# A change to a kernel

A Trainium2 kernel in raw Bass for eight cores. Each change is traced through the code before it is run; then its result is given, and at the end why.

## The inputs

From the reference program:

~~~python
D_MODEL = 1024
BATCH = 8
SEQ = 2048
DEPTH = 1
DEC_BATCH = 128
DEC_SEQ = 1
GLA_HEADS = 4
GLA_DK = 128
GLA_DV = 256
GLA_RANK = 16
GLA_TAU = 16.0
HGRN_HEADS = 8
HGRN_EXPAND = 128
HGRN_DV = 128
CHUNK = 64
DEEPNORM_ALPHA = (2.0 * DEPTH) ** 0.25
DEEPNORM_BETA = (8.0 * DEPTH) ** -0.25
NORM_EPS = 1e-5
GLA_K = GLA_HEADS * GLA_DK
GLA_V = GLA_HEADS * GLA_DV
HGRN_K = HGRN_HEADS * HGRN_EXPAND
HGRN_V = HGRN_HEADS * HGRN_DV
SPLITS = (GLA_K, GLA_K, GLA_V, GLA_V, GLA_RANK, HGRN_K, HGRN_K, HGRN_V, HGRN_V, D_MODEL, D_MODEL)
IN_DIM = int(sum(SPLITS))
SPLIT_POINTS = [int(s) for s in np.cumsum(SPLITS)[:-1]]
def setup_inputs(seed: int = 0) -> dict:
    key = jax.random.key(seed)
    ks = jax.random.split(key, 16)
    f32 = jnp.float32
    nrm = lambda k, shape, s: (jax.random.normal(k, shape, f32) * s)
    return {
        "x_prompt": nrm(ks[0], (BATCH, SEQ, D_MODEL), 1.0),
        "x_sample": nrm(ks[1], (DEC_BATCH, DEC_SEQ, D_MODEL), 1.0),
        "state_gla": nrm(ks[2], (DEPTH, DEC_BATCH, GLA_HEADS, GLA_DK, GLA_DV), 1.0),
        "state_hgrn": nrm(ks[3], (DEPTH, DEC_BATCH, HGRN_HEADS, HGRN_EXPAND, HGRN_DV), 0.5),
        "w_in": nrm(ks[4], (DEPTH, D_MODEL, IN_DIM), D_MODEL ** -0.5),
        "w_gate_lr": nrm(ks[5], (DEPTH, GLA_RANK, GLA_K), GLA_RANK ** -0.5),
        "b_gate_lr": nrm(ks[6], (DEPTH, GLA_K), 0.1),
        "gla_norm_g": 1.0 + nrm(ks[7], (DEPTH, GLA_HEADS, GLA_DV), 0.02),
        "w_br_gla": nrm(ks[8], (DEPTH, GLA_V, D_MODEL), DEEPNORM_BETA * GLA_V ** -0.5),
        "hgrn_lb_param": nrm(ks[9], (DEPTH + 1, HGRN_K), 0.1),
        "hgrn_norm_g": 1.0 + nrm(ks[10], (DEPTH, HGRN_HEADS, HGRN_DV), 0.02),
        "w_br_hgrn": nrm(ks[11], (DEPTH, HGRN_V, D_MODEL), DEEPNORM_BETA * HGRN_V ** -0.5),
        "w_out": nrm(ks[12], (DEPTH, D_MODEL, D_MODEL), DEEPNORM_BETA * D_MODEL ** -0.5),
        "ln_g": 1.0 + nrm(ks[13], (DEPTH, D_MODEL), 0.02),
        "ln_b": nrm(ks[14], (DEPTH, D_MODEL), 0.02),
    }
~~~

## The kernel

This version passes the check below. Parts that the changes do not touch are left out, as marked.

~~~python
import numpy as np
import concourse.bass as bass
import concourse.mybir as mybir
from concourse.bass_utils import run_bass_kernel_spmd
F32 = mybir.dt.float32
BF16 = mybir.dt.bfloat16
AF = mybir.ActivationFunctionType
ALU = mybir.AluOpType
NCORES = 8
D = 1024
T = 2048
NS = 16
TT = T + NS
NBLK = 4
BLK = 512
# ... lines 16 to 24 left out
QSC = 128.0 ** -0.5
# ... lines 26 to 31 left out
    def up(self, *tag, by=1):
        self.n += by
        self.events[tag] = self.n
        return by
    def at(self, *tag):
        return 1 if self.known is None else self.known[tag]
# ... lines 38 to 40 left out
        self.gla = self.u < 4
        self.nh = 1 if self.gla else 2
# ... lines 43 to 51 left out
    def i(self, h):
        return self.s % 2 if self.gla else h
# ... lines 54 to 60 left out
    def alloc(self, name, shape, dtype):
        size = 2 if dtype == BF16 else 4
        for s in shape[1:]:
            size *= s
        size = (size + 63) // 64 * 64
        assert self.cur + size <= self.top, (name, self.cur, size, self.top)
        t = self.nc.alloc_sbuf_tensor_at(name, list(shape), dtype, offset=self.cur)
        self.cur += size
        return t
def build_program(known):
# ... lines 71 to 91 left out
    R = nc.alloc_psum_tensor("R", [128, 2048], F32)
    O = nc.alloc_psum_tensor("O", [128, 1024], F32)
    X = nc.alloc_psum_tensor("X", [128, 1024], F32)
    sb = SBAlloc(nc)
# ... lines 96 to 99 left out
    ident_b = sb.alloc("identb", [128, 128], BF16)
    U4 = sb.alloc("U4", [128, 4, 128], BF16)
# ... lines 102 to 113 left out
    one_t = sb.alloc("one_t", [128, 1], F32)
    eps2 = sb.alloc("eps2", [128, 1], F32)
    warm = sb.alloc("warm", [128, 64], F32)
# ... lines 117 to 129 left out
    sq = [sb.alloc(f"sq{i}", [128, 512], F32) for i in range(2)]
    g = [sb.alloc(f"g{i}", [128, 512], F32) for i in range(2)]
    region3 = sb.cur
    sb.cur = region
    wga = sb.alloc("wga", [128, 8, 16], BF16)
    wlr = sb.alloc("wlr", [16, 512], BF16)
    gaT = sb.alloc("gaT", [16, TT], BF16)
    assert sb.cur <= region2 + 4096
# ... lines 138 to 144 stand in the diff
    G = [sb.alloc(f"G{i}", [128, 2, 512], F32) for i in range(2)]
    P = sb.alloc("P", [128, 4, 256], F32)
# ... lines 147 to 156 left out
    sb.cur = region
# ... lines 158 to 171 left out
    sb.cur = (nc.sbuf_base + 63) // 64 * 64 + 8 * TT * 2 + 16 * TT * 2
    xt = [sb.alloc(f"xt{i}", [128, D], F32) for i in range(8)]
    sigs = {}
    def sig(name):
        sigs[name] = Sig(nc, name, known)
        return sigs[name]
    steps = [Step(s) for s in range(32)]
# ... lines 179 to 184 left out
    ld_c = sig("ld_c")
    ld_lbp, ld_wga, ld_wlr, ld_gc = sig("ld_lbp"), sig("ld_wga"), sig("ld_wlr"), sig("ld_gc")
    ld_x = [sig(f"ld_x{b}") for b in range(5)]
    ld_x0 = [sig(f"ld_x0_{j}") for j in range(4)]
    ld_w = [[sig(f"ld_w{i}_{j}") for j in range(4)] for i in range(2)]
    ld_S0 = [sig(f"ld_S0{i}") for i in range(2)]
# ... lines 191 to 196 stand in the diff
    st_y = [sig(f"st_y{i}") for i in range(8)]
    const_pool, const_dve, lb_act = sig("const_pool"), sig("const_dve"), sig("lb_act")
    fill_done, mm1_done, u_done = sig("fill_done"), sig("mm1_done"), sig("u_done")
    o_done, ssq_done, smp_done = sig("o_done"), sig("ssq_done"), sig("smp_done")
    f1_done, f2_done = sig("f1_done"), sig("f2_done")
# ... lines 202 to 208 stand in the diff
    mrg_dve, z_dve, ln_dve = sig("mrg_dve"), sig("z_dve"), sig("ln_dve")
    ebl_pool, qe_pool, conv_pool = sig("ebl_pool"), sig("qe_pool"), sig("conv_pool")
    t1_pool, s0b_pool, fin_pool = sig("t1_pool"), sig("s0b_pool"), sig("fin_pool")
    mt_pool, y_pool = sig("mt_pool"), sig("y_pool")
    ring = []
    bank_of = {}
    def group_step(k):
        return 4 * (k // 4) + 2 + k % 4
    def sp_program(e):
        e.dma_start(out=fin[:, 128:256], in_=wga_d).then_inc(ld_wga.s, ld_wga.up(by=16))
        e.dma_start(out=P[0:16, 0:2, :].rearrange("p c t -> p (c t)"), in_=wlr_d).then_inc(ld_wlr.s, ld_wlr.up(by=16))
        e.dma_start(out=negb[:], in_=bgl_d).then_inc(ld_c.s, ld_c.up(by=16))
# ... lines 221 to 235 stand in the diff
                u = k // 4
                e.wait_ge(fin_pool.s, fin_pool.at(u, 0 if u < 4 else 1))
                e.dma_start(out=pf_d[u], in_=fin[:]).then_inc(st_fin.s, st_fin.up(u, by=16))
            if k + 2 < 32:
                e.wait_ge(st_S0[sl].s, st_S0[sl].at(k))
                e.wait_ge(s0b_pool.s, s0b_pool.at(k))
                sp_load(e, k + 2)
# ... lines 243 to 248 left out
        e.dma_start(out=lng[:], in_=lng_d).then_inc(ld_lng.s, ld_lng.up(by=16))
        e.dma_start(out=lnb[:], in_=lnb_d).then_inc(ld_lnb.s, ld_lnb.up(by=16))
# ... lines 251 to 256 left out
        for ti in range(ntile):
# ... lines 258 to 261 left out
            e.wait_ge(y_pool.s, y_pool.at(ti))
            e.dma_start(out=y_d[r0:r0 + m, :], in_=xt[ti % 8][0:m, :]).then_inc(
# ... lines 264 to 269 stand in the diff
    def sp_rows(e, k):
        u, r = k // 4, 4 * (k % 4)
        p = u % 2
        nk = 128 if u < 4 else 256
        if k > 0:
            e.wait_ge(smp_done.s, smp_done.at("out", k - 1, 1))
        e.wait_ge(s_dve.s, s_dve.at("kt", u))
        e.dma_start(out=krow[:, :, 0:nk], in_=s_kt[p][r:r + 4, 0:nk]).then_inc(ld_kr.s, ld_kr.up(k, by=16))
        e.dma_start(out=vrow[:], in_=s_v[p][r:r + 4, :]).then_inc(ld_vr.s, ld_vr.up(k, by=16))
# ... lines 279 to 285 left out
    def pool_program(e):
# ... lines 287 to 301 left out
        e.affine_select(out=U4[:], in_=U4[:], pattern=[[0, 4], [1, 128]], compare_op=ALU.is_ge, fill=0.0,
                        base=0, channel_multiplier=-1).then_inc(const_pool.s, const_pool.up("U4"))
        e.wait_ge(const_pool.s, const_pool.at("m1"))
        e.memset(msk[:, :, 0:1], 0.0).then_inc(const_pool.s, const_pool.up("msk"))
        for b in range(1, 4):
            e.dma_start(out=xT[:, :, b * BLK:(b + 1) * BLK],
                        in_=xb_d[b].rearrange("p (c t) -> p c t", c=8)).then_inc(ld_x[b].s, ld_x[b].up(by=16))
        pool_ebl(e, steps[0], 0)
        for s in range(NSTEP + 1):
            st = steps[s] if s < NSTEP else None
            p = steps[s - 1] if s > 0 else None
            if st is not None and st.u < 7:
                for j in ((0, 1), (2,), (3,), ())[st.b]:
                    if j < (3 if st.u + 1 < 4 else 4):
                        if st.u > 0:
                            e.wait_ge(fill_done.s, fill_done.at("v", 4 * st.u - 1, 1))
                        pool_weights(e, st.u + 1, j)
            elif st is not None and st.b < 2:
                e.wait_ge(fill_done.s, fill_done.at("v", 27, 1))
                pool_fw(e, st.b)
            elif st is None:
# ... lines 323 to 328 stand in the diff
            if st is not None and st.gla:
                if s + 1 < 16:
# ... lines 331 to 355 stand in the diff
                mt_pool.s, mt_pool.up(k))
            if k in last_of and items[k][0] < 4:
# ... lines 358 to 372 left out
    def pool_t1(e, p):
        for j in range(2):
            e.wait_ge(rstd_act.s, rstd_act.at(p.s, "r"))
            e.tensor_tensor(G[p.w2][:, j, :], G[p.w2][:, j, :], rst[:, 0 if p.gla else j, :], op=ALU.mult).then_inc(
                t1_pool.s, t1_pool.up(p.s, j))
# ... lines 378 to 385 left out
    def pool_ebl(e, st, h):
        e.wait_ge(gate_act.s, gate_act.at(st.s, h, "E"))
        e.tensor_copy(EbL[st.s % 4][h][:], Eb[st.i(h)][:, :, 127]).then_inc(ebl_pool.s, ebl_pool.up(st.s, h))
# ... lines 389 to 402 left out
    def pool_samples(e, s):
        for k in range(32):
            if group_step(k) == s:
                pool_copy(e, k)
# ... lines 407 to 411 left out
    def pe_bank(e, key, reader, *tag):
        n = len(ring)
        if n >= 4:
            before, before_tag = ring[n - 4]
            e.wait_ge(before.s, before.at(*before_tag))
# ... lines 417 to 433 stand in the diff
        bank = pe_bank(e, ("ga", 0), ga_act, 0)
        e.wait_ge(const_dve.s, const_dve.at("wga"))
        for c in range(8):
            if c % 2 == 0:
                e.wait_ge(ld_x0[c // 2].s, ld_x0[c // 2].at())
            mm = e.matmul(bank[0:16, :], lhsT=wga[:, c, :], rhs=xT[:, c, 0:BLK], start=(c == 0), stop=(c == 7))
            if c % 2 == 1 and c < 7:
                pe_zeros(e, 8)
        mm.then_inc(fill_done.s, fill_done.up("ga", 0))
        e.wait_ge(const_dve.s, const_dve.at("wlr"))
# ... lines 444 to 450 stand in the diff
            if st.gla:
                pe_gla(e, st, p)
# ... lines 453 to 460 left out
    def pe_gla(e, st, p):
# ... lines 462 to 488 left out
        if p is not None:
            pe_output(e, p, 0)
        pe_v(e, st, 1)
        pe_late(e, s)
        if p is not None:
            pe_ssq(e, p)
    def pe_hgrn(e, st, p):
        s = st.s
# ... lines 497 to 518 stand in the diff
        n = BLK if b < 4 else NS
        bank = pe_bank(e, ("ga", b), ga_act, b)
        for c in range(8):
            mm = e.matmul(bank[0:16, 0:n], lhsT=wga[:, c, :], rhs=xT[:, c, b * BLK:b * BLK + n], start=(c == 0),
                          stop=(c == 7))
        mm.then_inc(fill_done.s, fill_done.up("ga", b))
    def pe_a(e, st):
        bank = pe_bank(e, ("a", st.s), gate_act, st.s, 0, "x")
        e.wait_ge(ga_act.s, ga_act.at(st.b))
        e.matmul(bank, lhsT=wlr[:, st.u * 128:(st.u + 1) * 128], rhs=gaT[:, st.t0:st.t0 + BLK], start=True,
                 stop=True).then_inc(fill_done.s, fill_done.up("a", st.s))
# ... lines 530 to 532 left out
    def pe_fm(e, st, name, h):
        if name == "f":
            base, width, reader, tag = st.wf, 256, gate_act, (st.s, h, "tanh")
        elif name == "r":
            base, width, reader, tag = st.wr, 256, silu_act, (st.s, "r", h)
        elif name == "k":
            base, width, reader, tag = st.wk, 128, ke_dve, (st.s, 0)
        elif st.gla:
            base, width, reader, tag = st.wq, 128, qe_dve, (st.s, 0)
        else:
            base, width, reader, tag = st.wq, 256, silu_act, (st.s, "q", h)
        if h == 0 and name != "k":
            pe_wait_weights(e, st, base)
        bank = pe_bank(e, (name, st.s, h), reader, *tag)
        for c in range(8):
            col = base + c * width + h * 128
            mm = e.matmul(bank, lhsT=wu[st.slot][:, col:col + 128], rhs=xT[:, c, st.t0:st.t0 + BLK], start=(c == 0),
                          stop=(c == 7))
        mm.then_inc(fill_done.s, fill_done.up(name, st.s, h))
    def pe_v(e, st, i):
        if i == 0:
            pe_wait_weights(e, st, st.wv)
        bank = pe_bank(e, ("v", st.s, i), v_dve, st.s, i)
        for j in range(2):
            for c in range(8):
                t0 = st.t0 + (2 * i + j) * 128
                mm = e.matmul(bank[:, j * 256:(j + 1) * 256], lhsT=xT[:, c, t0:t0 + 128],
                              rhs=wu[st.slot][:, st.wv + c * 256:st.wv + (c + 1) * 256], start=(c == 0), stop=(c == 7))
        mm.then_inc(fill_done.s, fill_done.up("v", st.s, i))
    def pe_mm1(e, p, h):
        i = p.i(h)
        e.wait_ge(ke_dve.s, ke_dve.at(p.s, h))
        if p.gla:
# ... lines 566 to 579 stand in the diff
                e.wait_ge(rstd_act.s, rstd_act.at(p.s - 1, "ln"))
        for c in range(4):
            x0 = c * 256 if p.gla else h * 512 + c * 128
            e.matmul(X[:, x0:x0 + p.dv], lhsT=kd[i][:, c, :], rhs=vbf[p.w2][:, c, vs], start=True, stop=True).then_inc(
                u_done.s, u_done.up(p.s, h, c))
    def pe_output(e, p, h):
        i = p.i(h)
        e.wait_ge(mask_dve.s, mask_dve.at(p.s, h))
        for j in (range(2) if p.gla else (h,)):
            e.wait_ge(conv_pool.s, conv_pool.at(p.s, j))
            if p.s > 0:
                e.wait_ge(on_dve.s, on_dve.at(p.s - 1, j))
            for c in range(4):
                out = O[:, j * 512 + c * 128:j * 512 + (c + 1) * 128]
                first = p.b == 0 and c == 0
                mm = e.matmul(out, lhsT=vbf[p.w2][:, c, j * 128:(j + 1) * 128], rhs=ATb[i][:, c, :], start=True,
                              stop=first)
# ... lines 597 to 603 stand in the diff
        if p.gla:
            e.matmul(X[:, 0:512], lhsT=ones_g[:], rhs=sqr[:, 0, :], start=True, stop=False)
            mm = e.matmul(X[:, 0:512], lhsT=ones_g[:], rhs=sqr[:, 1, :], start=False, stop=True)
        else:
            e.matmul(X[:, 0:512], lhsT=ones_h[:], rhs=sqr[:, 0, :], start=True, stop=True)
            e.wait_ge(sq_act.s, sq_act.at(p.s, 1))
            mm = e.matmul(X[:, 512:1024], lhsT=ones_h[:], rhs=sqr[:, 1, :], start=True, stop=True)
        mm.then_inc(ssq_done.s, ssq_done.up(p.s))
    def pe_early(e, s):
        for k in range(32):
            if group_step(k) == s - 1:
                pe_readout(e, k)
    def pe_mid(e, s):
        st = steps[s]
        for k in range(32):
            if group_step(k) == s:
                pe_outer(e, k)
        if st.b == 0:
            pe_sample(e, st.u)
    def pe_late(e, s):
        if s % 4 == 1:
            pe_keys(e, s // 4)
        if s % 4 == 2 and s >= 6:
            pe_sample_ssq(e, (s - 6) // 4)
    def pe_sample(e, u):
        st = steps[4 * u]
        bank = pe_bank(e, ("smp", u), s_dve, "v", u)
        w = wu[st.slot]
        if st.gla:
# ... lines 633 to 648 left out
        for c in range(8):
            mm = e.matmul(bank[0:NS, 256:512], lhsT=xT[:, c, T:TT], rhs=w[:, st.wv + c * 256:st.wv + (c + 1) * 256],
                          start=(c == 0), stop=(c == 7))
        mm.then_inc(smp_done.s, smp_done.up("p", u))
    def pe_keys(e, u):
        p = u % 2
        e.wait_ge(s_dve.s, s_dve.at("kb", u))
        bank = pe_bank(e, ("kt", u), s_dve, "kt", u)
# ... lines 657 to 677 left out
    def pe_readout(e, k):
        u = k // 4
        p = u % 2
        e.wait_ge(s0b_pool.s, s0b_pool.at(k))
        bank = pe_bank(e, ("ro", k), so_dve, k)
        for n in range(4):
            for j in range(2):
                q = 4 * (k % 4) + n
                mm = e.matmul(bank[:, j * 4 + n:j * 4 + n + 1], lhsT=S0b[:, n, j * 128:(j + 1) * 128],
                              rhs=s_qb[p][:, 0 if u < 4 else j, q:q + 1], start=True, stop=True)
        mm.then_inc(smp_done.s, smp_done.up("ro", k))
    def pe_sample_ssq(e, u):
        e.wait_ge(s_act.s, s_act.at("sq", u))
        bank = pe_bank(e, ("ssq", u), s_act, "ln", u)
        if u < 4:
            e.matmul(bank[:, 0:NS], lhsT=ones_g[:], rhs=s_sq[:, 0, :], start=True, stop=False)
            mm = e.matmul(bank[:, 0:NS], lhsT=ones_g[:], rhs=s_sq[:, 1, :], start=False, stop=True)
        else:
            mm = e.matmul(bank[:, 0:2 * NS], lhsT=ones_h[:], rhs=s_sq[:].rearrange("p j t -> p (j t)"), start=True,
                          stop=True)
        mm.then_inc(smp_done.s, smp_done.up("ssq", u))
    def pe_merge(e):
        p = steps[31]
        for k, (dc, b) in enumerate(items):
            t0, n = tb[b], tb[b + 1] - tb[b]
            if b == 0:
                e.wait_ge(ld_fw[dc % 4].s, ld_fw[dc % 4].at(dc))
            for i in range(4):
# ... lines 706 to 714 stand in the diff
                elif k == 2 and i == 0:
                    pe_ssq(e, p)
                    pe_readout(e, 30)
                    pe_outer(e, 31)
                elif k == 3 and i == 0:
                    pe_readout(e, 31)
                elif k == 4 and i == 0:
                    pe_sample_ssq(e, 7)
                w0 = (dc % 2) * 4096 + i * 1024
                w = wu[(dc % 4) // 2]
                if i < 2:
                    bank = pe_bank(e, ("mg", k, i), th_act, k, i)
                else:
                    bank = pe_bank(e, ("mg", k, i), mrg_dve, k, i - 2)
                    if k == 6 and i == 2:
                        e.wait_ge(on_dve.s, on_dve.at(31, 1))
                    elif k == 8 and i == 2:
                        e.wait_ge(son_dve.s, son_dve.at(7, 1))
                for c in range(8):
# ... lines 734 to 737 left out
                    mm = e.matmul(bank[:, 0:n], lhsT=w[:, w0 + c * 128:w0 + (c + 1) * 128], rhs=rhs, start=(c == 0),
                                  stop=(c == 7))
                mm.then_inc(f1_done.s, f1_done.up(k, i))
    def pe_final(e):
        e.wait_ge(ld_wo.s, ld_wo.at())
        for ti in range(ntile):
            r0 = ti * 128
            m = min(128, TT - r0)
            bank = (O, X)[ti % 2]
# ... lines 747 to 749 left out
            for hh in range(2):
                for c in range(8):
                    mm = e.matmul(bank[0:m, hh * 512:(hh + 1) * 512], lhsT=mT[:, c, r0:r0 + m],
                                  rhs=wo[:, c, hh * 512:(hh + 1) * 512], start=(c == 0), stop=(c == 7))
            mm.then_inc(f2_done.s, f2_done.up(ti))
    def act_program(e):
# ... lines 756 to 762 left out
        for s in range(NSTEP):
            st = steps[s]
            p = steps[s - 1] if s > 0 else None
            if st.gla:
# ... lines 767 to 773 left out
                e.activation(out=warm[:, 2 * s:2 * s + 1], in_=one_t[:], func=AF.Exp).then_inc(warm_act.s, warm_act.up(s, "exp"))
# ... lines 775 to 778 left out
                elif p is not None:
                    act_squares(e, p)
                if p is not None:
                    act_rstd(e, p)
                act_sample_second(e, s)
            else:
                for h in range(2):
                    e.wait_ge(fill_done.s, fill_done.at("f", s, h))
                    if s > 16:
# ... lines 788 to 811 stand in the diff
                    e.activation(out=Eb[h][:].rearrange("p c t -> p (c t)"), in_=g[h][:], func=AF.Exp).then_inc(
# ... lines 813 to 821 stand in the diff
            x = xt[ti % 8]
            r = rs2[ti % 4]
            e.wait_ge(ln_dve.s, ln_dve.at(ti, "mean"))
            if ti > 0:
                e.wait_ge(norm_act.s, norm_act.at(ti - 1, "sq"))
            e.activation(out=sqj[0:m, :], in_=x[0:m, :], func=AF.Square, bias=nm[ti % 4][0:m, :],
                         accum_out=vs2[ti % 4][0:m, :]).then_inc(norm_act.s, norm_act.up(ti, "sq"))
            e.wait_ge(norm_act.s, norm_act.at(ti, "sq"))
# ... lines 830 to 848 left out
    def act_silu_r(e, st, j):
        e.wait_ge(fill_done.s, fill_done.at("r", st.s, j))
        if st.s >= 2:
            e.wait_ge(on_dve.s, on_dve.at(st.s - 2, j))
        e.activation(out=G[st.w2][:, j, :], in_=bank_of["r", st.s, j], func=AF.Silu).then_inc(
            silu_act.s, silu_act.up(st.s, "r", j))
# ... lines 855 to 874 left out
    def act_squares(e, p):
        e.wait_ge(o_done.s, o_done.at(p.s, 1))
        e.activation(out=sqr[:].rearrange("p j t -> p (j t)"), in_=O[:], func=AF.Square).then_inc(
            sq_act.s, sq_act.up(p.s, 0))
    def act_square(e, p, h):
        e.wait_ge(o_done.s, o_done.at(p.s, h))
        e.activation(out=sqr[:, h, :], in_=O[:, h * 512:(h + 1) * 512], func=AF.Square).then_inc(
            sq_act.s, sq_act.up(p.s, h))
    def act_rstd(e, p):
        n = 512 if p.gla else 1024
        r = rst[:].rearrange("p j t -> p (j t)")[:, 0:n]
        e.wait_ge(ssq_done.s, ssq_done.at(p.s))
        if p.s > 0:
            e.wait_ge(t1_pool.s, t1_pool.at(p.s - 1, 1))
        e.activation(out=r, in_=X[:, 0:n], func=AF.Ln, scale=1.0, bias=eps_t[:]).then_inc(
            rstd_act.s, rstd_act.up(p.s, "ln"))
        e.wait_ge(rstd_act.s, rstd_act.at(p.s, "ln"))
        e.activation(out=r, in_=r, func=AF.Exp, scale=-0.5).then_inc(rstd_act.s, rstd_act.up(p.s, "r"))
    def act_sample_first(e, s):
        if s % 4 == 1:
            u = s // 4
            raw = sraw[u % 2]
            e.wait_ge(s_dve.s, s_dve.at("raw", u))
            if u < 4:
                e.activation(out=raw[:, 0:32], in_=raw[:, 0:32], func=AF.Silu).then_inc(s_act.s, s_act.up("silu", u))
            else:
                e.activation(out=raw[:, 0:32], in_=raw[:, 0:32], func=AF.Tanh, scale=-0.5).then_inc(
                    s_act.s, s_act.up("tanh", u))
                e.activation(out=raw[:, 32:96], in_=raw[:, 32:96], func=AF.Silu).then_inc(
                    s_act.s, s_act.up("silu", u))
        if s % 4 == 2 and s >= 6:
            act_sample_square(e, (s - 6) // 4)
# ... lines 907 to 909 left out
    def act_sample_second(e, s):
        if s % 4 == 1:
            u = s // 4
            raw, ee = sraw[u % 2], s_e[u % 2]
            if u < 4:
# ... lines 915 to 917 left out
                e.activation(out=ee[:, 0, :], in_=ee[:, 0, :], func=AF.Ln, scale=1.0, bias=one_t[:]).then_inc(
# ... lines 919 to 922 left out
            else:
                e.wait_ge(s_act.s, s_act.at("tanh", u))
                for h in range(2):
                    hd = 2 * (u - 4) + h
                    e.activation(out=ee[:, h, :], in_=raw[:, h * NS:(h + 1) * NS], func=AF.Ln,
                                 scale=nc1[:, hd:hd + 1], bias=c2[:, hd:hd + 1]).then_inc(
# ... lines 929 to 936 stand in the diff
        if u > 0:
            e.wait_ge(s_dve.s, s_dve.at("t", u - 1))
        e.activation(out=s_rs[:, 0:n, :].rearrange("p j t -> p (j t)"), in_=bank_of["ssq", u][:, 0:n * NS],
                     func=AF.Ln, scale=1.0, bias=eps_t[:]).then_inc(s_act.s, s_act.up("ln", u))
        e.wait_ge(s_act.s, s_act.at("ln", u))
        e.activation(out=s_rs[:, 0:n, :], in_=s_rs[:, 0:n, :], func=AF.Exp, scale=-0.5).then_inc(
            s_act.s, s_act.up("r", u))
    def act_merge(e):
# ... lines 945 to 950 stand in the diff
                e.wait_ge(f1_done.s, f1_done.at(k, i))
                if i == 0 and k >= 2:
                    e.wait_ge(mrg_dve.s, mrg_dve.at(k - 2, 0))
                elif i == 1 and k >= 2:
                    e.wait_ge(mt_pool.s, mt_pool.at(k - 2))
                e.activation(out=(tha, thb)[i][k % 2][:, 0:n], in_=bank_of["mg", k, i][:, 0:n], func=AF.Tanh,
                             scale=0.5).then_inc(th_act.s, th_act.up(k, i))
# ... lines 958 to 966 stand in the diff
        e.memset(eps_t[:], EPS).then_inc(const_dve.s, const_dve.up("eps"))
        e.memset(one_t[:], 1.0).then_inc(const_dve.s, const_dve.up("one"))
        e.memset(eps2[:], EPS / (ALPHA * ALPHA)).then_inc(const_dve.s, const_dve.up("eps2"))
        e.memset(ATb[0][:], 0.0).then_inc(const_dve.s, const_dve.up("zero"))
        e.wait_ge(ld_wga.s, ld_wga.at())
        e.tensor_copy(wga[:].rearrange("p c t -> p (c t)"), fin[:, 128:256]).then_inc(const_dve.s, const_dve.up("wga"))
        e.wait_ge(ld_wlr.s, ld_wlr.at())
        e.tensor_copy(wlr[:], P[0:16, 0:2, :].rearrange("p c t -> p (c t)")).then_inc(
            const_dve.s, const_dve.up("wlr"))
        e.wait_ge(ld_c.s, ld_c.at())
        e.tensor_scalar(negb[:], negb[:], -1.0, None, op0=ALU.mult).then_inc(const_dve.s, const_dve.up("negb"))
# ... lines 978 to 981 left out
        e.tensor_tensor(c2[:], lbp[:, 0:8], lbp[:, 8:16], op=ALU.subtract).then_inc(
            const_dve.s, const_dve.up("lbdiff"))
        e.wait_ge(lb_act.s, lb_act.at("th"))
        e.tensor_scalar(c1[:], c0[:], -0.25, 0.25, op0=ALU.mult, op1=ALU.add).then_inc(
            const_dve.s, const_dve.up("c1"))
        e.tensor_scalar(nc1[:], c0[:], 0.25, -0.25, op0=ALU.mult, op1=ALU.add).then_inc(
            const_dve.s, const_dve.up("nc1"))
        e.tensor_scalar(c2[:], c0[:], 0.25, 0.75, op0=ALU.mult, op1=ALU.add).then_inc(
# ... lines 990 to 999 stand in the diff
        for s in range(NSTEP):
            st = steps[s]
            p = steps[s - 1] if s > 0 else None
            pp = steps[s - 2] if s > 1 else None
# ... lines 1004 to 1011 left out
            if st.gla:
# ... lines 1013 to 1019 left out
                dve_mid(e, s)
                if 0 < s and s + 1 < 16:
                    dve_scan(e, steps[s + 1], 0)
                dve_small(e, s)
                dve_v(e, st, 0)
# ... lines 1025 to 1070 stand in the diff
        for c in range(4):
            x0 = c * 256 if p.gla else h * 512 + c * 128
            add = X[:, x0:x0 + p.dv]
            e.wait_ge(u_done.s, u_done.at(p.s, h, c // 2 * 2 + 1 if p.gla else 3))
            if c == 0 and p.b == 0:
                e.tensor_copy(P[:, 0, vs], add).then_inc(st_dve.s, st_dve.up(p.s, h, 0))
                continue
            if c > 0:
                e.wait_ge(st_dve.s, st_dve.at(p.s, h, c - 1))
                decay = EbL[p.s % 4][h][:, c - 1:c]
            else:
                e.wait_ge(st_dve.s, st_dve.at(p.s - 1, h, 3))
# ... lines 1083 to 1085 left out
    def dve_scan(e, st, h):
        i = st.i(h)
        e.wait_ge(gate_act.s, gate_act.at(st.s, h, "ln"))
        e.tensor_tensor_scan(g[i][:], msk[:].rearrange("p c t -> p (c t)"), g[i][:], 0.0, op0=ALU.mult,
                             op1=ALU.add).then_inc(scan_dve.s, scan_dve.up(st.s, h))
    def dve_v(e, st, i):
        e.wait_ge(fill_done.s, fill_done.at("v", st.s, i))
        e.tensor_copy(vbf[st.w2][:, 2 * i:2 * i + 2, :].rearrange("p c t -> p (c t)"),
                      bank_of["v", st.s, i]).then_inc(v_dve.s, v_dve.up(st.s, i))
    def dve_on(e, p, j):
        vc = p.vc0 + j
        e.wait_ge(t1_pool.s, t1_pool.at(p.s, j))
        e.scalar_tensor_tensor(onT[:, vc, p.t0:p.t0 + BLK], O[:, j * 512:(j + 1) * 512], gcol[:, vc:vc + 1],
                               G[p.w2][:, j, :], op0=ALU.mult, op1=ALU.mult).then_inc(on_dve.s, on_dve.up(p.s, j))
# ... lines 1100 to 1103 left out
    def dve_mid(e, s):
        for k in range(32):
            if group_step(k) == s:
                dve_update(e, k)
        if s % 4 == 0:
            u = s // 4
            raw = sraw[u % 2]
            n = 80 if u < 4 else 96
            e.wait_ge(smp_done.s, smp_done.at("p", u))
# ... lines 1113 to 1118 stand in the diff
        raw, kb, qb = sraw[u % 2], s_kb[u % 2], s_qb[u % 2]
        if u < 4:
            e.wait_ge(s_dve.s, s_dve.at("raw", u))
            e.tensor_scalar(qb[:, 0, :], raw[:, 48:64], QSC, None, op0=ALU.mult).then_inc(
                s_dve.s, s_dve.up("qb", u))
            e.tensor_copy(kb[:, 0, :], raw[:, 64:80]).then_inc(s_dve.s, s_dve.up("kb", u))
        else:
            e.wait_ge(s_act.s, s_act.at("silu", u))
            e.tensor_copy(qb[:].rearrange("p j t -> p (j t)"), raw[:, 32:64]).then_inc(s_dve.s, s_dve.up("qb", u))
            for h in range(2):
                hd = 2 * (u - 4) + h
                e.tensor_scalar(kb[:, h, :], raw[:, h * NS:(h + 1) * NS], c1[:, hd:hd + 1], c1[:, hd:hd + 1],
                                op0=ALU.mult, op1=ALU.add).then_inc(
                    s_dve.s, s_dve.up("kb", u) if h == 1 else s_dve.up("kb0", u))
    def dve_late(e, s):
        if s % 4 != 1:
            return
        u = s // 4
        nk = 128 if u < 4 else 256
        e.wait_ge(smp_done.s, smp_done.at("kt", u))
        e.tensor_copy(s_kt[u % 2][:, 0:nk], bank_of["kt", u][0:NS, 0:nk]).then_inc(s_dve.s, s_dve.up("kt", u))
# ... lines 1140 to 1157 left out
    def dve_readout(e, k):
        u = k // 4
        r = 4 * (k % 4)
        e.wait_ge(smp_done.s, smp_done.at("ro", k))
        e.tensor_copy(so[u % 2][:, :, r:r + 4],
                      bank_of["ro", k][:, 0:8].rearrange("p (j n) -> p j n", n=4)).then_inc(so_dve.s, so_dve.up(k))
    def dve_sample_on(e, u):
# ... lines 1165 to 1170 left out
        for j in range(2):
            sl = slice(r0 + j * NS, r0 + (j + 1) * NS)
            e.tensor_tensor(s_t[:, j, :], raw[:, sl], s_rs[:, 0 if u < 4 else j, :], op=ALU.mult).then_inc(
                s_dve.s, s_dve.up("t", u) if j == 1 else s_dve.up("t0", u))
        e.wait_ge(s_dve.s, s_dve.at("t", u))
        for j in range(2):
            e.scalar_tensor_tensor(onT[:, vc0 + j, T:TT], o[:, j, :], gcol[:, vc0 + j:vc0 + j + 1], s_t[:, j, :],
                                   op0=ALU.mult, op1=ALU.mult).then_inc(son_dve.s, son_dve.up(u, j))
    def dve_merge(e):
# ... lines 1180 to 1200 stand in the diff
            if k >= 2:
                e.wait_ge(mt_pool.s, mt_pool.at(k - 2))
            e.scalar_tensor_tensor(m1[k % 2][:, 0:n], tha[k % 2][:, 0:n], 1.0, bank_of["mg", k, 2][:, 0:n], op0=ALU.add,
                                   op1=ALU.mult).then_inc(mrg_dve.s, mrg_dve.up(k, 0))
            e.wait_ge(f1_done.s, f1_done.at(k, 3))
            e.wait_ge(th_act.s, th_act.at(k, 1))
            e.scalar_tensor_tensor(thb[k % 2][:, 0:n], thb[k % 2][:, 0:n], 1.0, bank_of["mg", k, 3][:, 0:n], op0=ALU.add,
                                   op1=ALU.mult).then_inc(mrg_dve.s, mrg_dve.up(k, 1))
# ... lines 1209 to 1314 left out
~~~

## The check

Each version is built for the chip and then run in the instruction-level simulator with its race detector on. The run must end, and the outputs must be finite and agree with the reference within bounds. A version can fail by a data race, a semaphore race, a deadlock, NaN or inf, wrong values, a read of memory that it has not written, or a refusal by the build. The simulator fills memory that was never written with NaN and refuses most reads of bytes that still belong to an earlier tile. The race detector takes semaphore waits and drains, with what follows from them, as order. Queue order serves between TensorE's matmuls and transposes, except in the row-tile case below; on another engine it does not order a compute instruction's write after an earlier compute instruction's read, whatever the distance. It also counts as data races, when nothing orders them, two engines on one PSUM bank and 32-partition quadrant, reads included; two matmuls from different row tiles of one tiling mode into one bank and quadrant; and two Pool instructions in which different Q7 cores both read or both write the same 16 partitions, the cores being counted from each operand's start partition. A wait on an engine's compute instruction covers its earlier compute instructions. Most reads of SBUF or PSUM bytes last written under another tensor's name are refused, padding included.

## Change 1, to the kernel above

~~~diff
--- before.py
+++ after.py
@@ -138,7 +138,7 @@
     sb.cur = region3
     Eb = [sb.alloc(f"Eb{i}", [128, 4, 128], F32) for i in range(2)]
     keT = [sb.alloc(f"keT{i}", [128, 4, 128], BF16) for i in range(2)]
-    QI = [sb.alloc(f"QI{i}", [128, 4, 256], BF16) for i in range(2)]
+    QI = [sb.alloc(f"QI{i}", [128, 4, 128], BF16) for i in range(2)]
     ATb = [sb.alloc(f"ATb{i}", [128, 4, 128], BF16) for i in range(2)]
     kd = [sb.alloc(f"kd{i}", [128, 4, 128], BF16) for i in range(2)]
     vbf = [sb.alloc(f"vbf{i}", [128, 4, 256], BF16) for i in range(2)]
@@ -191,6 +191,7 @@
     st_S0 = [sig(f"st_S0{i}") for i in range(2)]
     ld_kr, ld_vr = sig("ld_kr"), sig("ld_vr")
     st_fin = sig("st_fin")
+    kd_dma = [sig(f"kd_dma{i}") for i in range(2)]
     ld_fw = [sig(f"ld_fw{i}") for i in range(4)]
     ld_wo, ld_lng, ld_lnb = sig("ld_wo"), sig("ld_lng"), sig("ld_lnb")
     ld_xt = [sig(f"ld_xt{i}") for i in range(8)]
@@ -202,7 +203,7 @@
     ga_act, silu_act, gate_act = sig("ga_act"), sig("silu_act"), sig("gate_act")
     sq_act, rstd_act, s_act = sig("sq_act"), sig("rstd_act"), sig("s_act")
     th_act, norm_act, warm_act = sig("th_act"), sig("norm_act"), sig("warm_act")
-    mask_dve, kd_dve, st_dve = sig("mask_dve"), sig("kd_dve"), sig("st_dve")
+    mask_dve, st_dve = sig("mask_dve"), sig("st_dve")
     v_dve, scan_dve, ke_dve = sig("v_dve"), sig("scan_dve"), sig("ke_dve")
     qe_dve, on_dve, s_dve = sig("qe_dve"), sig("on_dve"), sig("s_dve")
     s0_dve, so_dve, son_dve = sig("s0_dve"), sig("so_dve"), sig("son_dve")
@@ -221,15 +222,26 @@
         e.dma_start(out=fin[:, 0:128], in_=xs_d).then_inc(ld_x[4].s, ld_x[4].up(by=16))
         e.dma_start(out=lbp[:], in_=lbp_d).then_inc(ld_lbp.s, ld_lbp.up(by=16))
         e.dma_start(out=gcol[:], in_=ng_d).then_inc(ld_gc.s, ld_gc.up(by=16))
-        e.wait_ge(fill_done.s, fill_done.at("k", 1, 0))
-        for k in range(2):
-            sp_load(e, k)
-        sp_rows(e, 0)
-        for k in range(32):
+        for s in range(34):
+            if s < 16:
+                sp_keys(e, steps[s], 0)
+            elif s < 32 and s % 4 != 1:
+                for h in range(2):
+                    sp_keys(e, steps[s], h)
+            if s == 1:
+                for k in range(2):
+                    sp_load(e, k)
+                sp_rows(e, 0)
+            k = s - 2
+            if k < 0:
+                continue
             sl = k % 2
             e.wait_ge(s0_dve.s, s0_dve.at(k, 3))
             e.dma_start(out=s1_d[k // 4, :, 4 * (k % 4):4 * (k % 4) + 4, :], in_=S0[sl][:]).then_inc(
                 st_S0[sl].s, st_S0[sl].up(k, by=16))
+            if 16 <= s < 32 and s % 4 == 1:
+                for h in range(2):
+                    sp_keys(e, steps[s], h)
             if k + 1 < 32:
                 sp_rows(e, k + 1)
             if k % 4 == 2:
@@ -264,6 +276,17 @@
                 st_y[ti % 8].s, st_y[ti % 8].up(ti, by=16))
         for i in range(8):
             e.wait_ge(st_y[i].s, st_y[i].at(ntile - 1 - (ntile - 1 - i) % 8))
+    def sp_keys(e, st, h):
+        s, i = st.s, st.i(h)
+        e.wait_ge(ke_dve.s, ke_dve.at(s, h))
+        if s > 16:
+            e.wait_ge(u_done.s, u_done.at(s - 1, h, 3))
+        elif s == 16:
+            e.wait_ge(u_done.s, u_done.at(14 + h, 0, 3))
+        elif s >= 2:
+            e.wait_ge(u_done.s, u_done.at(s - 2, 0, 3))
+        e.dma_start_transpose(out=kd[i][:], in_=keT[i][:].rearrange("p c t -> p (c t)")).then_inc(
+            kd_dma[i].s, kd_dma[i].up(s, h, by=16))
     def sp_load(e, k):
         e.dma_start(out=S0[k % 2][:], in_=s0_d[k // 4, :, 4 * (k % 4):4 * (k % 4) + 4, :]).then_inc(
             ld_S0[k % 2].s, ld_S0[k % 2].up(k, by=16))
@@ -323,6 +346,13 @@
                 e.wait_ge(fill_done.s, fill_done.at("v", 31, 1))
                 pool_fw(e, 2)
                 pool_fw(e, 3)
+            if st is not None and not st.gla:
+                if s > 16:
+                    pool_t1(e, steps[s - 2])
+                for h in range(2):
+                    pool_ebl(e, st, h)
+            elif st is None:
+                pool_t1(e, steps[30])
             if p is not None:
                 for h in range(p.nh):
                     pool_conv(e, p, h)
@@ -331,25 +361,27 @@
                     pool_ebl(e, steps[s + 1], 0)
                 pool_samples(e, s)
             elif st is not None:
-                pool_samples(e, s)
                 for h in range(2):
-                    pool_ebl(e, st, h)
-                    e.wait_ge(gate_act.s, gate_act.at(s, h, "E"))
+                    e.wait_ge(silu_act.s, silu_act.at(s, "q", h))
                     if p is not None and s > 16:
                         e.wait_ge(o_done.s, o_done.at(s - 1, h))
                     elif s == 16:
                         e.wait_ge(o_done.s, o_done.at(s - 1, 1))
-                    e.tensor_tensor(QI[h][:, :, 0:128], sq[h][:].rearrange("p (c t) -> p c t", t=128), Eb[h][:],
+                    e.tensor_tensor(QI[h][:], sq[h][:].rearrange("p (c t) -> p c t", t=128), Eb[h][:],
                                     op=ALU.mult).then_inc(qe_pool.s, qe_pool.up(s, h))
+                pool_samples(e, s)
             else:
                 pool_copy(e, 30)
-            if p is not None and st is not None:
+            if p is not None and st is not None and st.gla:
                 pool_t1(e, p)
         for k, (dc, b) in enumerate(items):
             t0, n = tb[b], tb[b + 1] - tb[b]
             if k == 2:
                 pool_copy(e, 31)
+                e.wait_ge(o_done.s, o_done.at(31, 1))
+            elif k == 5:
                 pool_t1(e, steps[31])
+            elif k == 10:
                 e.wait_ge(on_dve.s, on_dve.at(31, 1))
             e.wait_ge(mrg_dve.s, mrg_dve.at(k, 1))
             e.tensor_tensor(mT[:, dc, t0:t0 + n], m1[k % 2][:, 0:n], thb[k % 2][:, 0:n], op=ALU.add).then_inc(
@@ -417,17 +449,6 @@
         ring.append((reader, tag))
         bank_of[key] = R[:, n % 4 * 512:(n % 4 + 1) * 512]
         return bank_of[key]
-    def pe_pair(e, key, reader, *tag):
-        if len(ring) % 2:
-            ring.append(ring[-4])
-        n = len(ring)
-        for i in range(2):
-            if n >= 4:
-                before, before_tag = ring[n - 4 + i]
-                e.wait_ge(before.s, before.at(*before_tag))
-        ring.extend([(reader, tag)] * 2)
-        bank_of[key] = R[:, n % 4 * 512:(n % 4 + 2) * 512].rearrange("p (c t) -> p c t", t=256)
-        return bank_of[key]
     def pe_program(e):
         e.wait_ge(const_dve.s, const_dve.at("zero"))
         pe_zeros(e, 14)
@@ -444,7 +465,7 @@
         pe_a(e, steps[0])
         pe_zeros(e, 8)
         e.wait_ge(const_pool.s, const_pool.at("oh"))
-        e.wait_ge(const_dve.s, const_dve.at("qi", 1))
+        e.wait_ge(const_dve.s, const_dve.at("identb"))
         for s in range(NSTEP):
             st = steps[s]
             p = steps[s - 1] if s > 0 else None
@@ -497,22 +518,20 @@
         pe_fm(e, st, "f", 0)
         pe_fm(e, st, "f", 1)
         pe_mm1(e, p, 0)
-        pe_fm(e, st, "q", 0)
+        pe_v(e, st, 0)
         if p.nh == 2:
             pe_mm1(e, p, 1)
+        pe_v(e, st, 1)
         pe_early(e, s)
-        pe_update(e, p, 0)
+        pe_fm(e, st, "q", 0)
+        for h in range(p.nh):
+            pe_update(e, p, h)
         pe_fm(e, st, "q", 1)
-        if p.nh == 2:
-            pe_update(e, p, 1)
         pe_fm(e, st, "r", 0)
-        pe_output(e, p, 0)
+        for h in range(p.nh):
+            pe_output(e, p, h)
+        pe_mid(e, s)
         pe_fm(e, st, "r", 1)
-        pe_mid(e, s)
-        if p.nh == 2:
-            pe_output(e, p, 1)
-        pe_v(e, st, 0)
-        pe_v(e, st, 1)
         pe_late(e, s)
         pe_ssq(e, p)
     def pe_ga(e, b):
@@ -566,14 +585,15 @@
             e.wait_ge(qe_dve.s, qe_dve.at(p.s, 0))
         else:
             e.wait_ge(qe_pool.s, qe_pool.at(p.s, h))
-        bank = pe_pair(e, ("m", p.s, h), kd_dve, p.s, h)
+        bank = pe_bank(e, ("m", p.s, h), mask_dve, p.s, h)
         for c in range(4):
-            mm = e.matmul(bank[:, c, :], lhsT=keT[i][:, c, :], rhs=QI[i][:, c, :], start=True, stop=True)
+            mm = e.matmul(bank[:, c * 128:(c + 1) * 128], lhsT=keT[i][:, c, :], rhs=QI[i][:, c, :], start=True,
+                          stop=True)
         mm.then_inc(mm1_done.s, mm1_done.up(p.s, h))
     def pe_update(e, p, h):
         i = p.i(h)
         vs = p.vs(h)
-        e.wait_ge(kd_dve.s, kd_dve.at(p.s, h))
+        e.wait_ge(kd_dma[i].s, kd_dma[i].at(p.s, h))
         if h == 0:
             e.wait_ge(v_dve.s, v_dve.at(p.s, 1))
             if p.s > 0:
@@ -597,7 +617,7 @@
                 if not first:
                     prev = Sbf[1 - p.w2][:, 3, j * 128:(j + 1) * 128] if c == 0 else Sbf[p.w2][:, c - 1,
                                                                                                j * 128:(j + 1) * 128]
-                    mm = e.matmul(out, lhsT=prev, rhs=QI[i][:, c, 0:128], start=False, stop=True)
+                    mm = e.matmul(out, lhsT=prev, rhs=QI[i][:, c, :], start=False, stop=True)
             mm.then_inc(o_done.s, o_done.up(p.s, j))
     def pe_ssq(e, p):
         e.wait_ge(sq_act.s, sq_act.at(p.s, 0))
@@ -706,9 +726,9 @@
                 if k == 0 and i < 2:
                     pe_mm1(e, p, i)
                 elif k == 0 and i == 2:
-                    pe_readout(e, 29)
                     pe_update(e, p, 0)
                     pe_update(e, p, 1)
+                    pe_readout(e, 29)
                     pe_outer(e, 30)
                 elif k == 1 and i in (1, 2):
                     pe_output(e, p, i - 1)
@@ -788,24 +808,15 @@
                         e.wait_ge(ke_dve.s, ke_dve.at(s - 1, h))
                     e.activation(out=th[h][:], in_=bank_of["f", s, h], func=AF.Tanh, scale=-0.5).then_inc(
                         gate_act.s, gate_act.up(s, h, "tanh"))
-                for h in range(2):
-                    e.wait_ge(fill_done.s, fill_done.at("q", s, h))
-                    e.activation(out=sq[h][:], in_=bank_of["q", s, h], func=AF.Silu).then_inc(
-                        silu_act.s, silu_act.up(s, "q", h))
-                act_silu_r(e, st, 0)
-                if not p.gla:
-                    act_square(e, p, 0)
-                act_silu_r(e, st, 1)
-                act_sample_first(e, s)
+                if s % 4 == 1:
+                    act_sample_first(e, s)
                 for h in range(2):
                     hd = st.hd + h
                     e.wait_ge(gate_act.s, gate_act.at(s, h, "tanh"))
                     e.activation(out=g[h][:], in_=th[h][:], func=AF.Ln, scale=nc1[:, hd:hd + 1],
                                  bias=c2[:, hd:hd + 1]).then_inc(gate_act.s, gate_act.up(s, h, "ln"))
-                if p.gla:
-                    act_squares(e, p)
-                else:
-                    act_square(e, p, 1)
+                if s > 16:
+                    act_rstd(e, steps[s - 2])
                 for h in range(2):
                     hd = st.hd + h
                     e.wait_ge(scan_dve.s, scan_dve.at(s, h))
@@ -813,9 +824,25 @@
                         gate_act.s, gate_act.up(s, h, "E"))
                     e.activation(out=g[h][:], in_=g[h][:], func=AF.Exp, scale=-1.0, bias=lc1[:, hd:hd + 1]).then_inc(
                         gate_act.s, gate_act.up(s, h, "I"))
-                act_rstd(e, p)
                 act_sample_second(e, s)
-            e.activation(out=warm[:, 2 * s + 1:2 * s + 2], in_=one_t[:], func=AF.Silu).then_inc(warm_act.s, warm_act.up(s, "silu"))
+                e.activation(out=warm[:, 2 * s:2 * s + 1], in_=one_t[:], func=AF.Silu).then_inc(
+                    warm_act.s, warm_act.up(s, "silu"))
+                for h in range(2):
+                    e.wait_ge(fill_done.s, fill_done.at("q", s, h))
+                    e.activation(out=sq[h][:], in_=bank_of["q", s, h], func=AF.Silu).then_inc(
+                        silu_act.s, silu_act.up(s, "q", h))
+                act_silu_r(e, st, 0)
+                if p.gla:
+                    act_squares(e, p)
+                else:
+                    act_square(e, p, 0)
+                    act_square(e, p, 1)
+                if s % 4 == 2:
+                    act_sample_first(e, s)
+                act_silu_r(e, st, 1)
+            if st.gla:
+                e.activation(out=warm[:, 2 * s + 1:2 * s + 2], in_=one_t[:], func=AF.Silu).then_inc(
+                    warm_act.s, warm_act.up(s, "silu"))
         act_merge(e)
         for ti in range(ntile):
             m = min(128, TT - ti * 128)
@@ -929,8 +956,10 @@
                         s_act.s, s_act.up("e2", u, h))
                 e.wait_ge(s_act.s, s_act.at("e2", u, 1))
                 e.activation(out=ee[:], in_=ee[:], func=AF.Exp).then_inc(s_act.s, s_act.up("e", u))
-        if s % 4 == 2 and s >= 6:
+        if s < 16 and s % 4 == 2 and s >= 6:
             act_sample_rstd(e, (s - 6) // 4)
+        elif s > 16 and s % 4 == 3:
+            act_sample_rstd(e, (s - 7) // 4)
     def act_sample_rstd(e, u):
         n = 1 if u < 4 else 2
         e.wait_ge(smp_done.s, smp_done.at("ssq", u))
@@ -945,6 +974,7 @@
         p = steps[31]
         e.wait_ge(ke_dve.s, ke_dve.at(31, 1))
         e.wait_ge(qe_pool.s, qe_pool.at(31, 1))
+        act_rstd(e, steps[30])
         for k, (dc, b) in enumerate(items):
             n = tb[b + 1] - tb[b]
             for i in range(2):
@@ -958,9 +988,8 @@
             if k == 1:
                 act_square(e, p, 0)
                 act_square(e, p, 1)
-            elif k == 2:
+            elif k == 4:
                 act_rstd(e, p)
-            elif k == 3:
                 act_sample_square(e, 7)
                 act_sample_rstd(e, 7)
     def dve_program(e):
@@ -990,10 +1019,6 @@
             const_dve.s, const_dve.up("lb"))
         e.wait_ge(const_pool.s, const_pool.at("ident"))
         e.tensor_copy(ident_b[:], ident_f[:]).then_inc(const_dve.s, const_dve.up("identb"))
-        e.wait_ge(const_dve.s, const_dve.at("identb"))
-        for i in range(2):
-            e.tensor_copy(QI[i][:, :, 128:256], ident_b[:].unsqueeze(1).broadcast_to([128, 4, 128])).then_inc(
-                const_dve.s, const_dve.up("qi", i))
         e.wait_ge(const_pool.s, const_pool.at("msk"))
         e.wait_ge(ld_gc.s, ld_gc.at())
         dve_scan(e, steps[0], 0)
@@ -1025,46 +1050,49 @@
                 dve_v(e, st, 1)
                 dve_late(e, s)
             else:
+                dve_v(e, st, 0)
                 if p.nh == 2:
                     dve_masked(e, p, 1)
+                dve_scan(e, st, 0)
+                dve_v(e, st, 1)
+                dve_scan(e, st, 1)
                 dve_early(e, s)
                 for h in range(2):
                     if h < p.nh:
                         dve_state(e, p, h)
                     dve_on(e, pp, h)
-                dve_mid(e, s)
-                dve_small(e, s)
-                dve_scan(e, st, 0)
-                dve_v(e, st, 0)
-                dve_scan(e, st, 1)
-                dve_v(e, st, 1)
-                dve_late(e, s)
                 for h in range(2):
                     e.wait_ge(gate_act.s, gate_act.at(s, h, "I"))
+                    if s > 16:
+                        e.wait_ge(kd_dma[h].s, kd_dma[h].at(s - 1, h))
+                    else:
+                        e.wait_ge(kd_dma[h].s, kd_dma[h].at(14 + h, 0))
                     e.scalar_tensor_tensor(keT[h][:].rearrange("p c t -> p (c t)"), th[h][:], 1.0, g[h][:], op0=ALU.add,
                                            op1=ALU.mult).then_inc(ke_dve.s, ke_dve.up(s, h))
-            if s % 4 == 2 and s >= 6:
-                dve_sample_on(e, (s - 6) // 4)
+                dve_small(e, s)
+                dve_mid(e, s)
+                dve_late(e, s)
         dve_merge(e)
         dve_final(e)
     def dve_gla_query(e, st):
         s, i = st.s, st.i(0)
         e.wait_ge(fill_done.s, fill_done.at("q", s, 0))
         e.wait_ge(gate_act.s, gate_act.at(s, 0, "E"))
-        e.scalar_tensor_tensor(QI[i][:, :, 0:128], bank_of["q", s, 0].rearrange("p (c t) -> p c t", t=128), QSC,
+        e.scalar_tensor_tensor(QI[i][:], bank_of["q", s, 0].rearrange("p (c t) -> p c t", t=128), QSC,
                                Eb[i][:], op0=ALU.mult, op1=ALU.mult).then_inc(qe_dve.s, qe_dve.up(s, 0))
     def dve_gla_key(e, st):
         s, i = st.s, st.i(0)
         e.wait_ge(fill_done.s, fill_done.at("k", s, 0))
         e.wait_ge(gate_act.s, gate_act.at(s, 0, "I"))
+        if s >= 2:
+            e.wait_ge(kd_dma[i].s, kd_dma[i].at(s - 2, 0))
         e.tensor_tensor(keT[i][:].rearrange("p c t -> p (c t)"), bank_of["k", s, 0], g[i][:], op=ALU.mult).then_inc(
             ke_dve.s, ke_dve.up(s, 0))
     def dve_masked(e, p, h):
         i = p.i(h)
         e.wait_ge(mm1_done.s, mm1_done.at(p.s, h))
-        m = bank_of["m", p.s, h]
-        e.tensor_tensor(ATb[i][:], m[:, :, 0:128], U4[:], op=ALU.mult).then_inc(mask_dve.s, mask_dve.up(p.s, h))
-        e.tensor_copy(kd[i][:], m[:, :, 128:256]).then_inc(kd_dve.s, kd_dve.up(p.s, h))
+        m = bank_of["m", p.s, h].rearrange("p (c t) -> p c t", t=128)
+        e.tensor_tensor(ATb[i][:], m, U4[:], op=ALU.mult).then_inc(mask_dve.s, mask_dve.up(p.s, h))
     def dve_state(e, p, h):
         vs = p.vs(h)
         e.wait_ge(ebl_pool.s, ebl_pool.at(p.s, h))
@@ -1113,6 +1141,8 @@
             e.tensor_copy(raw[:, 0:n], bank_of["smp", u][:, 0:n]).then_inc(s_dve.s, s_dve.up("raw", u))
             e.tensor_copy(s_v[u % 2][:], bank_of["smp", u][0:NS, 256:512]).then_inc(s_dve.s, s_dve.up("v", u))
     def dve_small(e, s):
+        if s % 4 == 3 and s >= 7:
+            dve_sample_on(e, (s - 7) // 4)
         if s % 4 != 1:
             return
         u = s // 4
@@ -1180,21 +1210,21 @@
         p = steps[31]
         dve_masked(e, p, 0)
         dve_masked(e, p, 1)
-        dve_readout(e, 29)
         for h in range(2):
             dve_state(e, p, h)
             dve_on(e, steps[30], h)
+        dve_readout(e, 29)
         dve_update(e, 30)
         for k, (dc, b) in enumerate(items):
             n = tb[b + 1] - tb[b]
             if k == 2:
                 dve_readout(e, 30)
                 dve_update(e, 31)
+            elif k == 3:
+                dve_readout(e, 31)
+            elif k == 6:
                 for j in range(2):
                     dve_on(e, p, j)
-            elif k == 3:
-                dve_readout(e, 31)
-            elif k == 5:
                 dve_sample_on(e, 7)
             e.wait_ge(f1_done.s, f1_done.at(k, 2))
             e.wait_ge(th_act.s, th_act.at(k, 0))
~~~

### Trace

1. Hunks in order.
- QI shrinks from [128,4,256] to [128,4,128], 2 KiB less over the pair.
- `kd_dma` (two semaphores) replaces `kd_dve`.
- SP loops over s = 0..33, with `sp_keys` issuing `dma_start_transpose` from keT to kd.
- Pool: `pool_t1` and `pool_ebl` move; `pool_t1` now works on s-2 in HGRN; the merge waits move to k = 2, 5 and 10.
- PE: `pe_pair` is removed, the mask takes one bank, `pe_hgrn` is reordered (`pe_v` right after `pe_mm1`), and `pe_update` waits on `kd_dma`.
- ACT: HGRN order becomes tanh, Ln, rstd of s-2, Exp, samples, then the Silus. The sample rstd moves to s % 4 == 3 for s > 16. In the merge, rstd 31 and the sample-7 work move to k == 4.
- DVE: the `"qi"` fills go, HGRN is reordered with `dve_v` first, keT writes wait on `kd_dma`, `dve_sample_on` moves to s % 4 == 3, and the merge is shifted.

2. QI and space. Everything allocated after QI moves down by 2 KiB and nothing grows. The identity half of QI is gone; the remaining uses are `QI[i][:]` and `QI[i][:, c, :]`, all 128 wide. PE's start wait becomes `const_dve.at("identb")`, which is still incremented. The overlay tensors of the merge are in left-out lines, so their exact overlap is not formed here.

3. Transpose legality. `dma_start_transpose(out=kd[i][:], in_=keT...)` is bf16, 128 partitions, SBUF destination, issued from SP, which is HWDGE. The Trainium skill's DMA page asks for exactly that and forbids two transposing streams in flight; only SP transposes among the printed lines. Wanted contents are kd[t,c,k] = keT[k,c,t]; a [512,128] result split into four rows of 128 fits that shape. How the builder treats the 3-D destination is not printed.

4. Is kd or keT raced? The DMA reads after `ke_dve.at(s, h)` and overwrites after `u_done` of the previous user: s-2 for GLA, 14+h at s = 16, s-1 after. At s = 16, kd[0] belonged to step 14 and kd[1] to step 15, so 14+h is right. PE reads after `kd_dma[i].at(p.s, h)`. DVE rewrites keT after `kd_dma` of the same predecessor. Successive DMAs on one `kd_dma[i]` are separated, because `u_done` implies that PE saw the former full count. These orders hold.

5. Can SP's order stall? `group_step(k)` is k+2, so k = s-2 matches `dve_mid` at s. At s = 5 (k = 3): keys 5, store 3, then `sp_rows(4)` waits `kt` of u = 1, made in `dve_late(5)`; no step-5 instruction shown needs row 4. At s = 17, keys follow the store; DVE writes keT 17 before `dve_mid(17)`, and PE wants `kd_dma` of 17 only at step 18. Loads 0 and 1 still follow `fill_done("k",1)`, through `ke_dve.at(1,0)`. SP's order is sound so far.

6. X and rst. `pe_update(16)` runs in step 17 and waits `rstd_act.at(15, "ln")`. ACT step 17 runs `act_rstd(steps[15])` before the Exps, needing `ssq_done(15)` from the end of PE step 16 and `t1_pool(14,1)` from Pool step 15. `dve_on(pp)` at 17 takes t1 of 15, given by Pool at 17. Step 31's successor works too: `act_rstd(steps[30])` opens `act_merge`, and Pool at s = 32 runs t1 of 30.

7. Ring banks in HGRN: does the new order of `pe_v` and the later sample rstd form a cycle? At s = 18, `pe_late` runs `pe_sample_ssq(e, 3)`, whose `pe_bank(e, ("ssq", u), s_act, "ln", u)` takes a bank freed by `s_act` "ln" of 3. `pe_ssq` after it takes no ring bank. In step 19 the ring then takes f0, f1, m(18,0) and v(19,0). With ssq as entry n-4, `pe_v(19, 0)` waits for "ln" of 3. Any ring use in the left-out lines between would only bring that wait earlier in PE's order.

8. Who increments "ln" of 3? Under the change, `elif s > 16 and s % 4 == 3: act_sample_rstd(e, (s - 7) // 4)` gives u = 3 at s = 19. It stands in `act_sample_second(e, s)`, after the loop with `e.wait_ge(scan_dve.s, scan_dve.at(s, h))`. The old code ran it at s = 18, in the step of the matmul itself.

9. When does DVE scan 19? Its HGRN branch now begins `dve_v(e, st, 0)`, with `fill_done.at("v", 19, 0)`, and only later runs `dve_scan(e, st, 0)`. The skill's PSUM page calls the ScalarE and VectorE queues strict FIFO, so neither can pass its blocked instruction. The cycle: PE's `pe_v(19,0)` waits for ACT's "ln" 3; ACT waits for `scan_dve(19)`; DVE's scan sits behind `dve_v(19,0)`, which waits for PE's v(19,0). Nothing else raises `s_act` in ACT step 19 before that point, since `act_sample_first` runs only at s % 4 of 1 or 2. It never ends.

10. Do earlier steps escape? GLA uses s = 6, 10 and 14 for u = 0, 1 and 2, in the same step, so the first HGRN sample rstd is u = 3 at s = 19. At s = 17 and 18 no "ssq" bank precedes v. At s = 17, f0, f1, m, v0, m(1) and v1 need earlier readers in the ring; f0 is freed by the tanh, which ACT issues first, and m by `mask_dve`.

11. The merge. ACT's block `elif k == 4:` stands after the loop over i, so `act_sample_square(e, 7)` follows the wait on `f1_done.at(4, 0)`. PE's unchanged `elif k == 4 and i == 0: pe_sample_ssq(e, 7)` waits `s_act.at("sq", 7)` before it issues the (4, 0) matmuls. `act_sample_first` reaches only u = 6, at s = 30, so no other call makes that square. PE and ACT would block each other here too: a second cycle, independent of the first. Other merge moves are orderly: squares at k = 1, `pe_ssq` at k = 2, Pool t1 at 5, `dve_on` at 6, PE's wait at 6.

12. Weighing. Both cycles hold on every schedule, and the one at s = 19 is met first. A race before it was not found in the printed orders; a refusal of the transposing DMA's operand form stays possible but unsupported. Forecast: the run stops with PE, ACT and DVE waiting on each other in step 19.

Verdict before the run: it deadlocks (chance of passing: 3 in 100).

### Result

The version deadlocked.

~~~text
DeadlockException: Deadlock detected!
simulate(): machine quiescent with 5 timeline(s) still parked — deadlock:
  Core 0: ACT waits for DVE, DVE waits for PE, PE waits for ACT.
  Core 0: ACT is stuck at I-9046 (EventSemaphore, just before kernel.py:823): scan_dve (Sem177) is 22 and must be >= 23. DVE I-10834 (TensorScalarPtr, kernel.py:1117) would add 1, but comes 5 instructions after I-10829, where DVE is stuck; 25 more instructions would add to it.
  Core 0: DVE is stuck at I-10829 (EventSemaphore, just before kernel.py:1121): fill_done (Sem157) is 143 and must be >= 144. PE I-3013 (Matmult, kernel.py:578) would add 1, but comes 16 instructions after I-2997, where PE is stuck; 101 more instructions would add to it.
  Core 0: PE is stuck at I-2997 (EventSemaphore, just before kernel.py:578): s_act (Sem170) is 31 and must be >= 32. ACT I-9054 (Activation, kernel.py:968) would add 1, but comes 8 instructions after I-9046, where ACT is stuck; 28 more instructions would add to it.
  Core 0: PL is stuck at I-7991 (EventSemaphore, just before kernel.py:420): gate_act (Sem167) is 92 and must be >= 93. ACT I-9047 (Activation, kernel.py:823) would add 1, but comes 1 instruction after I-9046, where ACT is stuck; 99 more instructions would add to it.
  Core 0: SP is stuck at I-7381 (EventSemaphore, just before kernel.py:288): ke_dve (Sem178) is 22 and must be >= 23. DVE I-10873 (TensorScalarPtr, kernel.py:1070) would add 1, but comes 44 instructions after I-10829, where DVE is stuck; 25 more instructions would add to it.
~~~

## Trying a fix

Steps 8 and 9 of the trace found the stop: s_act 31 of 32 is "ln" of 3, scan_dve 22 of 23 is the scan of (19, 0), and fill_done 143 of 144 is v(19, 0). Step 11's merge cycle is mended too: "ln" must precede the scan wait, "sq" 7 the (4, 0) matmuls.

~~~diff
--- before.py
+++ after.py
@@ -818,4 +818,6 @@
                 if s > 16:
                     act_rstd(e, steps[s - 2])
+                    if s % 4 == 3:
+                        act_sample_rstd(e, (s - 7) // 4)
                 for h in range(2):
                     hd = st.hd + h
@@ -959,6 +961,4 @@
         if s < 16 and s % 4 == 2 and s >= 6:
             act_sample_rstd(e, (s - 6) // 4)
-        elif s > 16 and s % 4 == 3:
-            act_sample_rstd(e, (s - 7) // 4)
     def act_sample_rstd(e, u):
         n = 1 if u < 4 else 2
@@ -989,5 +989,5 @@
                 act_square(e, p, 0)
                 act_square(e, p, 1)
-            elif k == 4:
+            elif k == 3:
                 act_rstd(e, p)
                 act_sample_square(e, 7)
~~~

The sample rstd of step 19 then needs only the "ssq" matmul of PE step 18 and "t" of 2, so its bank is free before v(19, 0). In the merge, the square at k = 3 needs readout 31, which PE issues at (3, 0), and precedes PE's wait at (4, 0). Counts are unchanged in number. The remaining risk is a race in the merge, where the shrunken QI moves tensors under overlays in left-out lines. A pass is somewhat likelier than not. Chance of passing: 66 in 100.

The patched version failed with a data race.

~~~text
RaceCondition: Single-core race (core 0)
WRITE(wu1_46) without proper synchronization with prior op READ(wu1_46) which is PE instruction #4126, but this WRITE is only synchronized with PE instructions through #4125. The current op is SDMA packets on SWDGE queue 0 (qPoolDynamic) engines 0,1,2,3,4,5,6,7,8,9,10,11,12,13,14,15 (#38 on engine 0).
Prior Instruction I-5267 :  PE Matmult out=[dt.float32@R_set+1024:[[2048, 128], [1, 512]]] in=[dt.bfloat16@xT_43_set+1536:[[16512, 128], [1, 512]], dt.bfloat16@wu1_46_set+4224:[[8192, 128], [1, 128]]] start_tensor_calc=True stop_tensor_calc=False tile_size=(128, 128) tile_position=(0, 0) 
[cut]
~~~

### A second try, on top of the first

The first fault is gone: no deadlock is reported, and a race that it hid now shows. A Pool DMA writes wu1 while PE may still read it; PE is ordered only through #4125, before #4126. That matmul streams xT from 1536, so b = 3, and takes 128 columns at 4224 = 4096 + 128: `pe_fm` of h = 1, likely "r" of step 31 (u = 7, slot 1). `pool_fw(e, 3)` fills that half of wu[1] for dc = 3, after only `fill_done.at("v", 31, 1)`. The change moved `pe_v` ahead of q and r in `pe_hgrn`, so "v" no longer ends a step's weight reads; the second r does. The wait must name ("r", s, 1). The waits on 27 and, for u > 4, on 4u - 1 have the same slip. Step 15 is GLA and still ends with v. The message is cut.

~~~diff
--- before.py
+++ after.py
@@ -338,11 +338,11 @@
                     if j < (3 if st.u + 1 < 4 else 4):
                         if st.u > 0:
-                            e.wait_ge(fill_done.s, fill_done.at("v", 4 * st.u - 1, 1))
+                            e.wait_ge(fill_done.s, fill_done.at("r" if st.u > 4 else "v", 4 * st.u - 1, 1))
                         pool_weights(e, st.u + 1, j)
             elif st is not None and st.b < 2:
-                e.wait_ge(fill_done.s, fill_done.at("v", 27, 1))
+                e.wait_ge(fill_done.s, fill_done.at("r", 27, 1))
                 pool_fw(e, st.b)
             elif st is None:
-                e.wait_ge(fill_done.s, fill_done.at("v", 31, 1))
+                e.wait_ge(fill_done.s, fill_done.at("r", 31, 1))
                 pool_fw(e, 2)
                 pool_fw(e, 3)
~~~

The second r is the last matmul group of an HGRN step that reads the step's weights, so each refill follows every read of its slot. No cycle arises: before that r, PE needs only Pool work of the same or earlier steps, which Pool has issued by then. No count or space changes. The remaining risk is another wait on "v" in left-out lines, or a race of the merge overlays, which the stop hid. A pass is likelier than not. Chance of passing: 77 in 100.

The patched version passed the check.

The run confirms that both cycles and the reported race are gone; the patched version was not run on a chip. The patch cures them, but no run tested the 27 or 4u - 1 wait alone. "needs only" omits `act_rstd(e, steps[s - 2])` ahead. "after only" is false, as the order reached #4125. "must" is too strong: a later PE signal would serve. The body of `pool_fw` is left out, so its target was inferred from the half of `wu` that `pe_merge` reads. `act_rstd(e, p)` of step 31 did not need to leave k == 4; only the sample square did.

## Why change 1 failed

The rule is in the code: `pe_bank` makes PE wait for the reader of the ring entry four back, so that reader must not need what PE issues after the wait. Before the change the Ln ran in the step of its matmul, and DVE issued scan 0 before v 0.

The second fault has its own rule: a wait that frees a weight slot must cover the last matmul that reads it. Before the change `pe_v(e, st, 1)` was that in `pe_hgrn`, so Pool's waits on "v" held; the deadlock hid their loss.

A chip would hang on the cycle too: VectorE and ScalarE queues are strict FIFO, and the Trainium skill's page on debugging hangs names unsatisfiable waits as a cause.

The trace in hindsight. Steps 7 to 9 decided the first run, and the message confirms their cycle at step 19.

Step 2 is false: "Everything allocated after QI moves down by 2 KiB". Allocations after the later `sb.cur = region` do not move, as `region` predates QI, and `xt` starts at an offset computed from `nc.sbuf_base`. The verdict did not use this.

Step 11's second cycle is right by the code but was not reached in the failing version. The patched version lacks it: the block with the square stands at `k == 3`.

The trace did not set Pool's weight refills against the new place of `pe_v`, so it missed the race that the first try's run reported.

Step 3's open operand form is settled for the builder and the simulator, since the patched version passed with that transpose unchanged; that settles nothing about a chip. Step 2's merge overlay and step 7's caveat rested on left-out lines, without effect.

To carry over. When engine orders are reshuffled around a shared bank ring, find for each bank request the reader four entries back, and check that the reader's engine reaches it without needing, directly or through other engines, anything that the requesting engine issues after its wait for that bank. Then check each wait that stood for the end of a step: the instruction that it names may no longer be the last reader.
